# A change to a kernel

A Trainium2 kernel in raw Bass. Each change is traced through the code before it is run; then its result is given, and at the end why.

## The inputs

From the reference program:

~~~python
D_MODEL = 1024
BATCH = 1
SEQ = 1024
DEPTH = 1
DEC_BATCH = 8
DEC_SEQ = 1
PAST_LEN = 4096
PAGE_SIZE = 128
HEAD_DIM = 64
N_HEADS = D_MODEL // HEAD_DIM
MIX_WIDTH = N_HEADS * HEAD_DIM
NSA_HEADS = N_HEADS // 2
SB_HEADS = N_HEADS - NSA_HEADS
NSA_KV_HEADS = 2
NSA_GROUP = NSA_HEADS // NSA_KV_HEADS
CMP_BLOCK = 32
CMP_STRIDE = 16
CMP_HIDDEN = 2 * HEAD_DIM
SEL_BLOCK = 64
N_SEL = 16
N_LOCAL_FORCED = 2
WINDOW = 512
Q_BLOCK = 128
SEL_Q_BLOCK = 64
D_FF = ((8 * D_MODEL + 3 * 256 - 1) // (3 * 256)) * 256
ROPE_THETA = 10000.0
EPS = 1e-6
NEG = -1e30
Q_NSA_W = NSA_HEADS * HEAD_DIM
KV_NSA_W = 3 * 2 * NSA_KV_HEADS * HEAD_DIM
GATE_W = 3 * NSA_HEADS
SB_W = 3 * SB_HEADS * HEAD_DIM
OFF_KV = Q_NSA_W
OFF_GATE = OFF_KV + KV_NSA_W
OFF_SB = OFF_GATE + GATE_W
PROJ_W = OFF_SB + SB_W
kernel_name = 'hymba_nsa_stickbreaking_decode_step'
~~~

The reference program's inputs, by name, type and shape:

~~~text
x_prompt: float32 [1, 1024, 1024]
x_sample: float32 [8, 1, 1024]
cache_nsa_kv: float32 [1, 320, 128, 4, 2, 64]
cache_sb_kv: float32 [1, 320, 128, 2, 8, 64]
state_nsa_window: float32 [1, 8, 512, 2, 2, 64]
page_table: int32 [8, 32]
g_attn: float32 [1, 1024]
w_in: float32 [1, 1024, 2840]
g_q: float32 [1, 64]
g_k: float32 [1, 3, 64]
w_cmp1_k: float32 [1, 2048, 128]
w_cmp2_k: float32 [1, 128, 64]
pe_cmp_k: float32 [1, 32, 64]
w_cmp1_v: float32 [1, 2048, 128]
w_cmp2_v: float32 [1, 128, 64]
pe_cmp_v: float32 [1, 32, 64]
g_out_nsa: float32 [1, 8, 64]
g_out_sb: float32 [1, 8, 64]
w_out: float32 [1, 1024, 1024]
g_ffn: float32 [1, 1024]
w_gate_up: float32 [1, 1024, 5632]
w_down: float32 [1, 2816, 1024]
~~~

## The kernel

This version passes the check below. Parts that the changes do not touch are left out, as marked.

~~~python
import math
from contextlib import ExitStack
import numpy as np
import concourse.bass as bass
from concourse import mybir
F32 = mybir.dt.float32
F32R = mybir.dt.float32r
BF16 = mybir.dt.bfloat16
I32 = mybir.dt.int32
U32 = mybir.dt.uint32
ALU = mybir.AluOpType
ACT = mybir.ActivationFunctionType
AX = mybir.AxisListType
P = 128
D = 1024
SEQ = 1024
NB = 8
PAST = 4096
PAGE = 128
NPAGE = PAST // PAGE
# ... lines 21 to 27 left out
PROJ = 2840
KT = D // P
TILES = SEQ // P
NCP = (SEQ - 32) // 16 + 1
NCS = (PAST + 1 - 32) // 16 + 1
NBLK = PAST // 64
# ... lines 34 to 36 left out
SCALE = HD ** -0.5
COLS = [(0, 512), (512, 1024), (1024, 1304), (1304, 1816), (1816, 2328), (2328, 2840)]
GATE0, SBQ0, SBK0 = 1280, 1304, 1816
# ... lines 40 to 42 left out
def constants():
# ... lines 44 to 46 left out
    rot = np.stack([np.cos(ang), np.cos(ang), -np.sin(ang), np.sin(ang)], 1).astype(np.float32)
# ... lines 48 to 54 left out
    cmask = cmask.reshape(TILES, P, 64).transpose(1, 0, 2)
# ... lines 56 to 78 left out
    return {
        "c_rot": rot.reshape(TILES + 1, P, 128), "c_ident": np.eye(P, dtype=np.float32),
# ... lines 81 to 83 left out
def project(nc, io, g):
    with ExitStack() as ctx:
        sb = lambda n, s, t=F32: ctx.enter_context(nc.sbuf_tensor(n, s, t))
        ps = lambda n, s, t=F32: ctx.enter_context(nc.psum_tensor(n, s, t))
        sem = lambda n: g["sem"](n)
        KR, PR, NPG = 6, 4, NB * NPAGE
        g["z_s"] = io["h_s"][0:2 * P].rearrange("(p a) n -> p (a n)", p=P)
        w = sb("w_in_sb", [P, KT, PROJ])
        x = sb("x_sb", [P, 2, D])
        xT = sb("xT_sb", [P, 2, KT, P])
        pj = sb("proj_sb", [P, 2, PROJ])
        junk = sb("squares_sb", [P, D])
        ss = sb("ss_sb", [P, 2, 3])
        eps = sb("eps", [P, 1])
        graw = sb("gates_raw", [P, TILES + 1, 24])
        rot = sb("rot_sb", [P, TILES + 1, 2, HD])
        gat = sb("g_attn_col", [P, KT])
        gqk = sb("g_qk_sb", [P, 14, HD])
# ... lines 102 to 108 left out
        ts_hi = sb("turned_hi", [P, 14, P], F32R)
        ts_lo = sb("turned_lo", [P, 14, P], F32R)
        ts = sb("turned_sample", [P, 14, NB])
        zd = sb("z_all", [P, NB, NH, NPAGE])
# ... lines 113 to 118 stand in the diff
        pp = ps("pp", [P, 4, 512])
        pt = ps("pt", [P, 2, 512])
        w_loaded = [sem(f"w_loaded{c}") for c in range(6)]
        c_loaded, gat_loaded, table_loaded = sem("c_loaded"), sem("gat_loaded"), sem("table_loaded")
        x_loaded = [sem("x_loaded0"), sem("x_loaded1")]
        q_loaded = [sem("q_rows_loaded0"), sem("q_rows_loaded1")]
        k_loaded = [sem(f"key_page_loaded{r}") for r in range(KR)]
        x_rooted, x_rstd, x_turned, x_ready, eps_set = map(sem, ("x_rooted", "x_rstd", "x_turned", "x_ready", "eps_set"))
# ... lines 127 to 142 stand in the diff
                def load(n):
                    R, u = rows(n), n % 2
                    if n >= 2:
                        eng.wait_ge(x_rooted, n - 1)
                        eng.wait_ge(x_turned, 2 * (n - 1))
                    src = io["x_prompt"][0, (n - 1) * P:n * P, :] if n else io["x_sample"].rearrange("b t d -> (b t) d")
                    eng.dma_start(x[0:R, u, :], src).then_inc(x_loaded[u], 16)
                def key_page(m):
                    b, p = divmod(m, NPAGE)
                    if p == 0:
                        if b >= 2:
                            eng.wait_ge(multiplied, (b - 1) * NPAGE)
                        eng.dma_start(qb[:, b % 2], io["sbq_s"][b:b + 1, :].rearrange("o n -> (o n)").partition_broadcast(P)).then_inc(q_loaded[b % 2], 16)
                    if m >= KR:
# ... lines 157 to 187 stand in the diff
                eng.wait_ge(kv_stored, 32 * NTILE)
                eng.wait_ge(sb_stored, 16 * NTILE)
                eng.wait_ge(ts_stored, 32 * TILES)
                eng.wait_ge(sample_stored, 16)
            @block.gpsimd
            def _(eng):
                def multiply(m):
                    b, p = divmod(m, NPAGE)
                    if p == 0:
                        eng.wait_ge(q_loaded[b % 2], 16 * (b // 2) + 16)
                    eng.wait_ge(k_loaded[m % KR], 16 * (m // KR) + 16)
# ... lines 199 to 204 stand in the diff
            def _(eng):
                def square(n):
                    R, u = rows(n), n % 2
                    eng.wait_ge(x_loaded[u], 16 * (n // 2 + 1))
                    eng.drain()
                    eng.activation(junk[0:R, :], x[0:R, u, :], ACT.Square, accum_out=ss[0:R, u, 0:1])
                    if n == 0:
                        eng.wait_ge(eps_set, 1)
                    if n >= 2:
                        eng.wait_ge(x_rstd, n - 1)
                    eng.drain()
                    eng.activation(ss[0:R, u, 2:3], ss[0:R, u, 0:1], ACT.Sqrt, scale=1.0 / D, bias=eps[0:R, :]).then_inc(x_rooted, 1)
                def store_rows(n):
                    R, u, t0 = rows(n), n % 2, (n - 1) * P
                    k4 = kvo[0:R, 0:4, :].rearrange("p r e -> p (r e)")
                    k2 = kvo[0:R, 4:6, :].rearrange("p r e -> p (r e)")
                    eng.wait_ge(roped, n + 1)
                    if n >= 1:
                        eng.wait_ge(kv_stored, 32 * n)
                    rv = ro[0:R, 8:14, :].rearrange("p (r j) d -> p r (j d)", j=2)
                    kv = kvo[0:R, :, :].rearrange("p (r c) e -> p r c e", c=2)
                    pv = pj[0:R, u, 512:1280].rearrange("p (r c e) -> p r c e", r=3, c=2)
                    eng.activation(kv[:, :, 0, :], rv, ACT.Copy)
                    eng.activation(kv[:, :, 1, :], pv[:, :, 1, :], ACT.Copy).then_inc(kv_copied, 1)
# ... lines 229 to 235 stand in the diff
                    eng.wait_ge(turned_saved, 4 * n + 4)
                    if n == 0:
                        eng.dma_start(io["Ts"].rearrange("(m p) t -> p m t", p=P), ts[:, :, :], allow_slow_non_contiguous=True).then_inc(sample_stored, 16)
                        return
                    for name, part in (("T_hi", ts_hi), ("T_lo", ts_lo)):
                        eng.dma_start(io[name].rearrange("(m p) t -> p m t", p=P)[:, :, t0:t0 + P], part[:, :, :].bitcast(F32)).then_inc(ts_stored, 16)
                def round_turned(n, groups):
                    if n >= 2:
                        eng.wait_ge(ts_stored, 32 * (n - 1))
                    for b in groups:
                        eng.wait_ge(turned, 4 * n + b + 1)
                        for a, e, s in PARTS[b]:
# ... lines 248 to 276 stand in the diff
                    eng.activation(sq[0:R, 0:8, :].rearrange("p h d -> p (h d)"), pj[0:R, u, 0:512], ACT.Square)
# ... lines 278 to 287 stand in the diff
                eng.activation(g["gates"][0:NB, TILES, :], graw[0:NB, TILES, :], ACT.Sigmoid)
                store_turned(TILES)
            @block.tensor
            def _(eng):
                def x_transposes(n):
                    R, u = rows(n), n % 2
                    eng.wait_ge(x_loaded[u], 16 * (n // 2 + 1))
                    for b in range(2):
                        if n >= 1:
                            eng.wait_ge(x_ready, 2 * (n - 1) + b + 1)
                        for k in range(4):
                            mm = eng.transpose(px[:, b, k * P:k * P + R], x[0:R, u, (4 * b + k) * P:(4 * b + k + 1) * P], ident[0:R, 0:R])
                        mm.then_inc(x_turned, 1)
# ... lines 301 to 306 stand in the diff
                            eng.wait_ge(turned_saved, m - 1)
                        for k in range(4 * b, min(4 * b + 4, 14)):
                            if k < 4:
                                src = ro[0:R, 2 * k:2 * k + 2, :]
                            elif k < 6:
                                src = ro[0:R, 2 * k + 2:2 * k + 4, :]
                            else:
                                a = SBQ0 + (k - 6) * P
                                src = pj[0:R, u, a:a + P]
                            if k < 6:
# ... lines 317 to 342 stand in the diff
                def reduce(m):
                    b, p = divmod(m, NPAGE)
                    eng.wait_ge(multiplied, m + 1)
# ... lines 346 to 356 stand in the diff
                    eng.wait_ge(x_rooted, n + 1)
                    eng.reciprocal(ss[0:R, u, 1:2], ss[0:R, u, 2:3]).then_inc(x_rstd, 1)
                def rotate(n):
                    R, u = rows(n), n % 2
                    own = list(pages(n, 3))
                    eng.wait_ge(qk_squared, n + 1)
                    eng.tensor_reduce(hss[0:R, u, 0:14], sq[0:R, :, :], AX.X, ALU.add).then_inc(qk_summed, 1)
                    for m in own[0:2]:
# ... lines 365 to 371 stand in the diff
                    kk = pj[0:R, u, 512:1280].rearrange("p (r c j d) -> p r c j d", r=3, c=2, j=2)
                    eng.tensor_tensor(r1[0:R, 0:8, :], pj[0:R, u, 0:512].rearrange("p (h d) -> p h d", d=HD), rs[:, 0:8, :], ALU.mult)
                    eng.tensor_tensor(r1[0:R, 8:14, :].rearrange("p (r j) d -> p r j d", j=2), kk[:, :, 0, :, :], rs[:, 8:14, :].rearrange("p (r j) d -> p r j d", j=2), ALU.mult)
                    for m in own[2:4]:
                        reduce(m)
                    eng.drain()
                    if n == 0:
                        eng.wait_ge(c_loaded, 16 * 16)
                    eng.tensor_tensor(r1[0:R], r1[0:R], gqk[0:R], ALU.mult)
                    for m in own[4:6]:
                        reduce(m)
                    eng.drain()
                    cos, sin = (rot[0:R, n, i, :].unsqueeze(1).broadcast_to([R, 14, HD]) for i in range(2))
                    eng.tensor_tensor(ra[0:R], r1[0:R], cos, ALU.mult)
                    swapped = r1[0:R].rearrange("p h (s d) -> p h s d", s=2)[:, :, 1::-1, :]
                    eng.tensor_tensor(rb[0:R].rearrange("p h (s d) -> p h s d", s=2), swapped, sin.rearrange("p h (s d) -> p h s d", s=2), ALU.mult)
                    if n >= 1:
                        eng.wait_ge(turned, 4 * n)
                        eng.wait_ge(kv_copied, n)
                    for m in own[6:8]:
                        reduce(m)
                    eng.drain()
                    eng.tensor_tensor(ro[0:R], ra[0:R], rb[0:R], ALU.add).then_inc(roped, 1)
                def save_turned(n, groups):
                    R = rows(n)
                    if n >= 2:
                        eng.wait_ge(ts_stored, 32 * (n - 1))
                    for b in groups:
                        if n == 0:
                            eng.wait_ge(turned, b + 1)
                        else:
                            eng.wait_ge(rounded, 4 * (n - 1) + b + 1)
                        for a, e, s in PARTS[b]:
                            src = pt[:, b % 2, :].rearrange("p (k r) -> p k r", k=4)[:, a:e, 0:R]
                            out = slice(4 * b + a, 4 * b + e)
                            if n == 0:
                                ins = eng.tensor_scalar(ts[:, out, :], src, s, None, ALU.mult)
                                continue
                            ins = eng.scalar_tensor_tensor(ts_lo[:, out, :], src, s, ts_hi[:, out, :].bitcast(F32), ALU.mult, ALU.subtract)
# ... lines 411 to 431 stand in the diff
    hold = lambda n, s, t=F32: held.enter_context(nc.sbuf_tensor(n, s, t))
    g["kc"] = hold("kc_turned_d", [P, NB, NCS])
    g["vc"] = g["late"][:, 8192:10240].rearrange("p (c x d) -> p c x d", c=2, x=NB * KVH)
# ... lines 435 to 440 left out
    with ExitStack() as ctx:
        sb = lambda n, s, t=F32: ctx.enter_context(nc.sbuf_tensor(n, s, t))
        ps = lambda n, s, t=F32: ctx.enter_context(nc.psum_tensor(n, s, t))
        sem = lambda n: g["sem"](n)
        QUARTER, HALF, FIRST, BIAS = 8 * 256, 8, 127, 65
# ... lines 446 to 449 left out
        g.update({"masks": right("masks_b", [P, 3, P], BF16), "cmask": right("cmask_b", [P, TILES, 64], BF16),
# ... lines 451 to 461 left out
        px = ps("px_c", [P, 4, 512])
# ... lines 463 to 466 left out
        w_loaded = [sem("cmp_w_loaded_k"), sem("cmp_w_loaded_v")]
# ... lines 468 to 471 left out
        turned, hidden_done, gelu_done, block_done, keys_saved, values_saved = map(
            sem, ("rows_turned_s", "hidden_done", "gelu_done", "block_done", "keys_saved", "values_saved"))
        hi_saved, rest_saved, w_rounded, w_rest = map(sem, ("rows_hi_saved", "rows_rest_saved", "cmp_w_rounded", "cmp_w_rest"))
        pe_turned, cols_zeroed, pe_rounded, pe_rest, bias_saved = map(sem, ("pe_turned", "cols_zeroed", "pe_rounded", "pe_rest", "bias_saved"))
# ... lines 476 to 478 left out
        cmaskf = g["late"][:, 10624:11136].rearrange("p (t c) -> p t c", t=TILES)
        ready_for_decode, masks_loaded = sem("decode_tables_loaded"), sem("masks_loaded")
        def load_quarter(eng, who, b, h):
            for i in OWN[who]:
                page = eng.value_load(pt[0:1, bass.ds(b * NPAGE + 8 * h + i, 1)], min_val=0, max_val=NPOOL - 1)
                half = 64 * (i % 2)
                for r in range(2):
                    rows = io["cache_nsa"][bass.ds(page * 64, 64), r, 0:256].rearrange("s (v d) -> s v d", v=4)
                    eng.dma_start(pg[half:half + 64, h, i // 2, :, r, :], rows).then_inc(rows_loaded[who][h], 16)
        def load_pages(eng, who):
            def quarter(b, h):
                if not isinstance(b, int):
                    eng.wait_ge(turned, b * 16 + 4 * h - 8)
                elif h == 3:
# ... lines 493 to 501 left out
        width = lambda b, hf: BIAS + 1 if b is None else FIRST + 1
# ... lines 503 to 516 left out
        with nc.Block() as block:
# ... lines 518 to 526 left out
            def _(eng):
                for kk, s in enumerate("kv"):
                    eng.dma_start(pe[:, kk, :], io[f"pe_cmp_{s}"][0].rearrange("(m r) d -> m (r d)", r=2)).then_inc(pe_loaded, 16)
                for k in range(4):
                    for r in range(2):
                        rows = io["nsa_p"][2 * P * k:2 * P * (k + 1), 0:256].rearrange("(p r) (v d) -> r p v d", r=2, v=4)[r]
                        eng.dma_start(pg[:, 3, k, :, r, :], rows).then_inc(prompt_loaded, 16)
                eng.dma_start(pt[:, :], io["page_table"].rearrange("b (o n) -> o (b n)", o=1)).then_inc(table_ready, 16)
                for kk, s in enumerate("kv"):
                    eng.dma_start(w1[:, kk], io[f"w_cmp1_{s}"][0].rearrange("(a j p) n -> p a j n", a=2, p=P)).then_inc(w_loaded[kk], 16)
                for kk, s in enumerate("kv"):
# ... lines 538 to 545 left out
                for name, src in (("ovl", io["c_ov"]), ("selc", io["c_sel"]), ("ranks", io["c_ranks"]), ("blk", io["c_blk"]), ("pageof", io["c_pageof"]),
                                  ("own", io["c_own"]), ("pti", io["page_table"].rearrange("b n -> n b")), ("wn", io["win_new"])):
                    eng.dma_start(d[name][...], src, allow_slow_non_contiguous=True).then_inc(ready_for_decode, 16)
# ... lines 549 to 554 left out
            def _(eng):
# ... lines 556 to 559 left out
                def turn_tile(b, hf, t):
# ... lines 561 to 569 left out
                    for v in range(4):
                        src = pg[:, h, j, v, :, :].rearrange("p r d -> p (r d)")
                        mm = eng.transpose(px[:, t % 4, v * P:(v + 1) * P], src, ident[:, :])
# ... lines 573 to 629 left out
            def place(xt, b, hf, t):
                at = 16 * t + (hf if b is not None else 0)
                return xt[:, slot(b, hf), :, :, at:at + 16]
            turned_tile = lambda t: px[:, t % 4, :].rearrange("p (v c j) -> p v j c", v=4, j=8)
# ... lines 634 to 637 left out
            def _(eng):
# ... lines 639 to 641 left out
                zero(xt_hi[:, 1, :, :, FIRST + 1:FIRST + 2], 1)
                zero(xt_lo[:, 1, :, :, FIRST + 1:FIRST + 2], 1).then_inc(cols_zeroed, 1)
# ... lines 644 to 648 left out
                for kk in range(2):
                    ins = eng.tensor_tensor(pe_place(xt_lo, kk), pe_col(kk), pe_place(xt_hi, kk).bitcast(F32), ALU.subtract)
                ins.then_inc(pe_rest, 1)
# ... lines 652 to 654 left out
                def rest_of_tile(b, hf, t):
# ... lines 656 to 659 left out
                    if border:
                        eng.tensor_copy(xt_lo[:, 0, :, :, 0:1], xt_lo[:, 1, :, :, FIRST:FIRST + 1])
# ... lines 662 to 671 left out
                def save_values(b):
                    eng.wait_ge(block_done, 2 if b is None else b * 2 + 4)
                    if b is None:
                        src = pv[0:NCP, 0:256].rearrange("p (v c d) -> p v c d", v=2, c=2)[:, :, 0, :]
                        eng.tensor_copy(vcp[0:NCP, :, 0:HD], src).then_inc(values_saved, 1)
# ... lines 677 to 700 left out
            def _(eng):
                def round_w(i):
                    if i % 2 == 0:
                        eng.wait_ge(w_loaded[i // 2], 16)
                    eng.activation(w1_hi[:, i // 2, i % 2], w1[:, i // 2, i % 2], ACT.Copy).then_inc(w_rounded, 1)
                def round_tile(b, hf, t):
# ... lines 707 to 710 left out
                    if b is not None and t == 0:
                        if not (isinstance(b, int) and b == 0 and hf == 0):
                            eng.wait_ge(hidden_done, b * 4 + 2 * hf)
                        if border:
                            eng.activation(xt_hi[:, 0, :, :, 0:1], xt_hi[:, 1, :, :, FIRST:FIRST + 1].bitcast(F32), ACT.Copy)
                    eng.activation(place(xt_hi, b, hf, t), turned_tile(t), ACT.Copy).then_inc(hi_saved, 1)
                def gelu(b, hf, kk):
                    eng.wait_ge(hidden_done, kk + 1 if b is None else b * 4 + 2 * hf + kk + 3)
                    if b is None:
                        eng.wait_ge(bias_saved, kk + 1)
                        n, at, all_ = NCP, 0, NCP
                    else:
                        n, at, all_ = FIRST + hf, FIRST * hf, NCS
                        if hf == 0:
                            eng.wait_ge(block_done, b * 2 + 1 + kk)
                    src = ph[:, kk, 0:2 * width(b, hf)].rearrange("p (v c) -> p v c", v=2)[:, :, 0:n]
                    out = hid[:, kk, 0:2 * all_].rearrange("p (v c) -> p v c", v=2)[:, :, at:at + n]
                    eng.activation(out, src, ACT.Gelu_apprx_tanh, bias=peb[:, kk:kk + 1]).then_inc(gelu_done, 1)
# ... lines 729 to 737 left out
                def first():
# ... lines 739 to 743 left out
                    for kk in range(2):
                        ins = eng.activation(pe_place(xt_hi, kk), pe_col(kk), ACT.Copy)
                    ins.then_inc(pe_rounded, 1)
# ... lines 747 to 753 left out
def attend_prompt(nc, io, g):
    with ExitStack() as ctx:
        sb = lambda n, s, t=F32: ctx.enter_context(nc.sbuf_tensor(n, s, t))
        ps = lambda n, s, t=F32: ctx.enter_context(nc.psum_tensor(n, s, t))
        sem = g["sem"]
# ... lines 759 to 771 left out
        S = ps("scores", [P, 2, 1024])
        PT = ps("turned_ps", [P, 2, 512])
# ... lines 774 to 792 left out
        vx_loaded, dec_loaded, ones_set, pool_steps = map(sem, ("vx_loaded", "dec_consts_loaded", "ones_set", "pool_steps"))
# ... lines 794 to 798 left out
        qk_done, max_done, z_copied, log_done, relu_done, scan_done, logw_ready, exp_done, stick_done, turned, pv_done, out_done, steps = map(sem, names)
# ... lines 800 to 803 left out
        logged, sp_done, cum_done, logw_done, weights_done, v_used, masked, row_done, row_saved, row_stored = map(sem, names)
# ... lines 805 to 835 left out
        with nc.Block() as block:
# ... lines 837 to 895 left out
            def _(eng):
# ... lines 897 to 918 left out
                    edges = [((tiles - 1) * P, 1 if kind == "sb" else 0)]
# ... lines 920 to 933 left out
                def transposes(N, m):
                    u, t, kind, lo, tiles = BACK[m % U]
                    f = front_of(m)
                    src = prs if kind == "sb" else pr[:, f % 2]
# ... lines 938 to 950 left out
                def product(N, kv, m):
                    u, t, kind, lo, tiles = BACK[m % U]
                    base = (m // U) * G
                    for b in range(G0[m % U], G0[m % U + 1]):
                        eng.wait_ge(saved[b % 2], N * (G // 2) + (base + b) // 2 + 1)
                    if m % 4 == 0 and not (zero(N) and m == 0):
                        eng.wait_ge(out_done, N * (U // 4) + m // 4)
                    if zero(N) and m == 1:
                        eng.wait_ge(vx_loaded, 64)
                        eng.wait_ge(ones_set, 1)
                    if m % H == 3:
                        eng.wait_ge(values_loaded[u], (N if m >= 0 else N - 1) * 16 + 16)
                    for c in range(tiles):
                        if kind == "cmp":
                            l, r = prT[:, m % 2, 0, :], vcp[:, bass.ds(kv, 1), :].rearrange("p o d -> p (o d)")
                        elif kind == "sb":
                            l, r = prT[:, m % 2, c, :], vs[:, u, c, :]
                        else:
                            l, r = prT[:, m % 2, c, :], vx[:, 0 if kind == "sel" else 1, lo + c, bass.ds(kv, 1), :].rearrange("p o d -> p (o d)")
                        mm = eng.matmul(O[:, OUT[kind]:OUT[kind] + r.shape[-1]], l, r, start=c == 0, stop=c == tiles - 1)
                    mm.then_inc(pv_done, 1)
# ... lines 972 to 1012 left out
            def save_groups(eng, N, m, e):
                tiles = BACK[m % U][4]
                base, first = (m // U) * G, G0[m % U]
                for b in range(first, G0[m % U + 1]):
# ... lines 1017 to 1024 left out
                    src = PT[:, b % 2, 0:k * P].rearrange("p (c q) -> p c q", q=P)
                    if e == 0:
                        eng.tensor_copy(out, src).then_inc(saved[0], 1)
                    else:
                        eng.activation(out, src, ACT.Copy).then_inc(saved[1], 1)
            @block.scalar
            def _(eng):
# ... lines 1032 to 1065 left out
                def save_row(h):
                    eng.wait_ge(row_done, h + 1)
                    eng.wait_ge(row_stored, h * 16 + 16)
                    eng.activation(orow[:, :], DB[0:1, :], ACT.Copy).then_inc(row_saved, 1)
# ... lines 1070 to 1102 left out
            def _(eng):
# ... lines 1104 to 1119 left out
                def scan(N, s):
# ... lines 1121 to 1126 left out
                    eng.tensor_tensor_scan(rev(dd), rev(lg), rev(rl), 0.0, ALU.add, ALU.add).then_inc(scan_done, 1)
# ... lines 1128 to 1142 left out
                        eng.tensor_copy(mix[:, t:t + 4, bass.ds(h * HD + 512, HD)], raw[:, t:t + 4, OUT["sb"]:NOUT])
# ... lines 1144 to 1200 left out
def attend_new(nc, io, g):
    with ExitStack() as ctx:
        sb = lambda n, s, t=F32: ctx.enter_context(nc.sbuf_tensor(n, s, t))
        sem = lambda n: g["sem"](n)
        X, ROWS, NG = NB * KVH, 64, NSEL - 2
        HB, HALF = NB // 2, 32
# ... lines 1207 to 1224 left out
        R, Q1, Q2 = (late[:, a:a + 512].rearrange("p (x j) -> p x j", j=NBLK) for a in (10240, 10752, 2560))
# ... lines 1226 to 1235 left out
        ps = ctx.enter_context(nc.psum_tensor("dec_ps", [P, 8, 512], F32))
# ... lines 1237 to 1239 left out
        SC, PT, RB, ID = ps[0:ROWS, 0], ps[:, 1], ps[:, 2], ps[:, 3]
# ... lines 1241 to 1246 left out
        (q_spread, pt_set, cmp_scored, cmp_max, cmp_exped, cmp_probs, cmp_turned, cmp_saved, outer_done, base_done,
         rows_done, oh_done, ids_done, ids_set, k_turned, k_saved, new_turned, new_saved, win_scored, win_max, win_exped,
         win_turned, win_saved, sel_scored, sel_max, sel_exped, sel_turned, sel_saved, o_done, o_read, o_ready, o_stored, outs_stored) = map(sem, names)
# ... lines 1250 to 1256 left out
        def forced(eng, b):
            for half, n in ((0, 0), (1, NPAGE - 1)):
                page = eng.value_load(pt[0:1, b * NPAGE + n:b * NPAGE + n + 1], min_val=0, max_val=NPOOL - 1)
                src = cache[bass.ds(page, 1), 64 * half:64 * half + 64, 256:512].rearrange("o s e -> (o s) e")
                eng.dma_start(kv[64 * half:64 * half + 64, b, 0, :], src).then_inc(forced_loaded[b], 16)
        def gather(eng, e, bs):
# ... lines 1263 to 1265 left out
            for i, (b, j, z) in enumerate(todo):
# ... lines 1267 to 1269 left out
                src = io["cache_blocks"][bass.ds(here, 1)].rearrange("o s u d -> (o s) u d")[:, 4 + j:8:2, :]
                h, c = 64 * (z % 2), 1 + z // 2
                dst = kv[h:h + 64, b, c, :].rearrange("p (u j d) -> p u j d", u=2, j=2)[:, :, j, :]
                eng.dma_start(dst, src).then_inc(sel_loaded[b][e], 16)
        with nc.Block() as block:
            @block.sync
            def _(eng):
# ... lines 1277 to 1287 left out
                for i, (dst, src) in enumerate(((out_rows(0), o[:, 0, :]), (out_rows(2), o[:, 1, :]),
                                                (out_rows(1)[0:HALF], o_sel[:, 0, :]), (out_rows(1)[HALF:ROWS], o_sel[:, 1, :]))):
                    eng.wait_ge(o_ready, i + 1)
                    eng.dma_start(dst, src).then_inc(o_stored, 16)
# ... lines 1292 to 1434 left out
            def _(eng):
# ... lines 1436 to 1444 left out
                for j in range(KVH):
                    for b in range(NB):
                        ins = eng.tensor_copy(qb[64 * j:64 * j + 64, b, 8 * b + 4 * j:8 * b + 4 * j + 4], qT[64 * j:64 * j + 64, :, b])
# ... lines 1448 to 1467 left out
                for c in range(2):
                    ins = eng.tensor_tensor(outer[:, c], pS[:, c, :].unsqueeze(2).broadcast_to([P, X, NBLK]), ovl[:, c, :].unsqueeze(1).broadcast_to([P, X, NBLK]), ALU.mult)
# ... lines 1470 to 1494 left out
                def save_out(i, denominator):
# ... lines 1496 to 1498 left out
                    ins = eng.tensor_reduce(o[:, i, :], om.rearrange("p x d -> p d x"), AX.X, ALU.add)
                    if denominator is not None:
                        eng.reciprocal(st[:, denominator, 2:3], st[:, denominator, 1:2])
                        eng.drain()
                        ins = eng.tensor_scalar(o[:, i, :], o[:, i, :], st[:, denominator, 2:3], None, ALU.mult)
# ... lines 1504 to 1555 left out
def mix_out(nc, io, g):
    with ExitStack() as ctx:
        sb = lambda n, s, t=F32: ctx.enter_context(nc.sbuf_tensor(n, s, t))
        ps = lambda n, s, t=F32: ctx.enter_context(nc.psum_tensor(n, s, t))
        sem = lambda n: g["sem"](n)
        NTILE = TILES + 1
        rows = lambda n: P if n < TILES else NB
# ... lines 1563 to 1567 left out
        RAW = 2
# ... lines 1569 to 1577 left out
        ss = sb("h_ss", [P, 2, 3])
# ... lines 1579 to 1583 left out
        px = ps("px2", [P, 2, 512])
        py = ps("py2", [P, 2, 512])
        ph = ps("ph2", [P, 2, 2, 512])
        gout_loaded, gffn_loaded, dec_loaded, eps_set = map(sem, ("g_out_loaded", "g_ffn_loaded", "dec_loaded", "eps_set2"))
        w_loaded = [sem(f"w_out_loaded{r}") for r in range(RAW)]
# ... lines 1589 to 1593 left out
        mix_ready, squared, summed, rooted16, normed, turned, mT_saved, projected, h_done, h_rooted, h_normed, h_turned, h_saved = map(sem, names)
# ... lines 1595 to 1602 left out
                def load_w(k):
                    if k >= RAW:
                        eng.wait_ge(w_rest, k - RAW + 1)
                    eng.dma_start(raw[:, k % RAW], wv[:, k]).then_inc(w_loaded[k % RAW], 16)
# ... lines 1607 to 1797 left out
def swiglu(nc, io, g):
    NF, NC, CW, KH = DFF // P, 3, TOK // 3, KT // 2
    NTILE = TILES + 1
    rows = lambda n: P if n < TILES else NB
    with ExitStack() as ctx:
        sb = lambda n, s, t=F32: ctx.enter_context(nc.sbuf_tensor(n, s, t))
# ... lines 1804 to 1806 left out
        QW = D // 4
        wd_raw = late[:, 0:2 * NF * QW].rearrange("p (u f n) -> p u f n", u=2, f=NF)
        wd_loaded = [g["sem"](f"wd_loaded{q}") for q in range(4)]
        wdv = io["w_down"][0].rearrange("(f p) (q n) -> q p f n", p=P, q=4)
        with ExitStack() as c2:
            sem = lambda n: g["sem"](n)
# ... lines 1813 to 1819 left out
            pg = c2.enter_context(nc.psum_tensor("pg", [P, 2, NC, 512], F32))
# ... lines 1821 to 1916 left out
        with ExitStack() as c2:
            sem = lambda n: g["sem"](n)
            py = c2.enter_context(nc.psum_tensor("py3", [P, 4, 512], F32))
            HF = NF // 2
# ... lines 1921 to 1924 left out
            hr = c2.enter_context(nc.sbuf_tensor("h_back", [P, 4, QW], F32))
# ... lines 1926 to 1931 left out
            CG = 4
# ... lines 1933 to 2031 left out
def build(nc, io):
    with ExitStack() as ctx:
        sb = lambda n, s, t=F32: ctx.enter_context(nc.sbuf_tensor(n, s, t))
        taken = []
        def new_sem(name):
            taken.append(nc.alloc_semaphore(name))
# ... lines 2038 to 2043 left out
        g = {"sem": new_sem, "ident": sb("ident", [P, P]), "gates": sb("gates", [P, TILES + 1, 24])}
# ... lines 2045 to 2071 left out
    arrays, io = {}, {}
# ... lines 2073 to 2077 left out
        io[name] = nc.dram_tensor("in_" + name, a.shape, mybir.dt.from_np(a.dtype), kind="ExternalInput").ap()
    for name, a in constants().items():
        arrays[name] = np.ascontiguousarray(a)
        io[name] = nc.dram_tensor(name, a.shape, F32, kind="ExternalInput").ap()
# ... lines 2082 to 2084 left out
        io[n] = flat(outs[n])
# ... lines 2086 to 2093 left out
        io[part] = scratch(part, (NT * HD, SEQ))
# ... lines 2095 to 2109 left out
~~~

## The check

Each version is built for the chip and then run in the instruction-level simulator with its race detector on. The run must end, and the outputs must be finite and agree with the reference within bounds. A version can fail by a data race, a semaphore race, a deadlock, NaN or inf, wrong values, a read of memory that it has not written, or a refusal by the build. The simulator fills memory that was never written with NaN and refuses most reads of bytes that still belong to an earlier tile.

## Change 1, to the kernel above

~~~diff
--- before.py
+++ after.py
@@ -113,6 +113,7 @@
         kr = sb("key_pages", [P, KR, 512])
         prod = sb("key_products", [P, PR, 512])
         qb = sb("sb_q_rows", [P, 2, 512])
+        xTs = sb("x_sample_turned", [P, KT, NB])
         sbq = qb[0:NB, 1, :]
         table = sb("page_row", [1, NPG], I32)
         px = ps("px", [P, 2, 512])
@@ -127,16 +128,18 @@
         proj_done, proj_saved = map(sem, ("proj_done", "proj_saved"))
         qk_squared, qk_summed, qk_rooted, roped, kv_copied = map(sem, ("qk_squared", "qk_summed", "qk_rooted", "roped", "kv_copied"))
         turned, turned_saved, sbq_scaled, sbq_stored = map(sem, ("turned", "turned_saved", "sbq_scaled", "sbq_stored"))
-        multiplied, reduced, rounded = map(sem, ("keys_multiplied", "keys_reduced", "turned_rounded"))
+        multiplied, reduced, rounded, summed = map(sem, ("keys_multiplied", "keys_reduced", "turned_rounded", "sample_summed"))
         PARTS = ([(0, 4, SCALE)], [(0, 2, 1.0), (2, 4, SCALE)], [(0, 2, SCALE), (2, 4, 1.0)], [(0, 2, 1.0)])
         kv_stored, sb_stored, ts_stored, sample_stored, z_stored = map(sem, ("kv_stored", "sb_stored", "ts_stored", "sample_stored", "z_stored"))
         NTILE = TILES + 1
         COLS = [(SBQ0, SBK0), (0, 512), (512, 1024), (1024, 1304), (1816, 2328), (2328, 2840)]
         rows = lambda n: P if n else NB
         ident = g["ident"]
-        PAGES = [(0, 0, 0, 8)] + [(8, 7, 8, 8)] * TILES
-        FIRST = [[sum(map(sum, PAGES[:n])) + sum(PAGES[n][:k]) for k in range(5)] for n in range(NTILE)]
+        PAGES = [(4, 6, 6, 8, 2), (0, 0, 0, 8, 4), (4, 0, 0, 8, 6)] + [(6, 6, 6, 8, 6)] * (TILES - 3)
+        PAGES.append((8, 7, 8, 8, NPG - sum(map(sum, PAGES)) - 31))
+        FIRST = [[sum(map(sum, PAGES[:n])) + sum(PAGES[n][:k]) for k in range(6)] for n in range(NTILE)]
         pages = lambda n, k: range(FIRST[n][k], FIRST[n][k + 1])
+        at = lambda n, c: 2 * c + n if n < 2 else 6 * n + c
         with nc.Block() as block:
             @block.sync
             def _(eng):
@@ -157,31 +160,26 @@
                         eng.wait_ge(multiplied, m - KR + 1)
                     page = eng.value_load(table[0:1, m:m + 1], min_val=0, max_val=NPOOL - 1)
                     eng.dma_start(kr[:, m % KR], io["cache_sb"][bass.ds(page * P, P), 0, :]).then_inc(k_loaded[m % KR], 16)
+                def load_w(c):
+                    a, b = COLS[c]
+                    eng.dma_start(w[:, :, a:b], wv[:, :, a:b]).then_inc(w_loaded[c], 16)
                 load(0)
                 eng.dma_start(gat[:, :], io["g_attn"].rearrange("a (k p) -> p (a k)", p=P), allow_slow_non_contiguous=True).then_inc(gat_loaded, 16)
                 wv = io["w_in"][0].rearrange("(k p) n -> p k n", p=P)
-                for c, (a, b) in enumerate(COLS):
-                    eng.dma_start(w[:, :, a:b], wv[:, :, a:b]).then_inc(w_loaded[c], 16)
-                    if c == 2:
-                        load(1)
+                load_w(0)
+                load(1)
                 eng.dma_start(table[:, :], io["page_table"].rearrange("b (o n) -> o (b n)", o=1)).then_inc(table_loaded, 16)
-                for h in range(8):
-                    eng.dma_start(gqk[:, h, :], io["g_q"][0].partition_broadcast(P)).then_inc(c_loaded, 16)
-                for r in range(3):
-                    for j in range(2):
-                        eng.dma_start(gqk[:, 8 + 2 * r + j, :], io["g_k"][0, r].partition_broadcast(P)).then_inc(c_loaded, 16)
-                eng.dma_start(rot[:, 0], io["c_rot"][TILES].rearrange("p (a e) -> p a e", a=2)).then_inc(c_loaded, 16)
-                eng.dma_start(rot[:, 1:NTILE], io["c_rot"][0:TILES].rearrange("n p (a e) -> p n a e", a=2)).then_inc(c_loaded, 16)
+                load_w(1)
+                load_w(2)
                 eng.wait_ge(table_loaded, 16)
                 eng.wait_ge(sbq_stored, 16)
-                for n in range(NTILE):
-                    for m in pages(n, 0):
-                        key_page(m)
-                    if n + 2 < NTILE:
-                        load(n + 2)
-                    for k in (1, 2, 3):
-                        for m in pages(n, k):
-                            key_page(m)
+                for m in range(NPG):
+                    key_page(m)
+                    if m in (2, 5, 8):
+                        load_w(m // 3 + 3)
+                    for n in range(2, NTILE):
+                        if m == (10 if n == 2 else FIRST[n - 1][1]):
+                            load(n)
                 eng.wait_ge(reduced, NPG)
                 eng.dma_start(g["z_s"], zd[:, :, :, :].rearrange("p b h n -> p (b h n)")).then_inc(z_stored, 16)
                 eng.wait_ge(z_stored, 16)
@@ -199,6 +197,13 @@
                     if m >= PR:
                         eng.wait_ge(reduced, m - PR + 1)
                     eng.tensor_tensor(prod[:, m % PR], kr[:, m % KR], qb[:, b % 2], ALU.mult).then_inc(multiplied, 1)
+                for h in range(8):
+                    eng.dma_start(gqk[:, h, :], io["g_q"][0].partition_broadcast(P)).then_inc(c_loaded, 16)
+                for r in range(3):
+                    for j in range(2):
+                        eng.dma_start(gqk[:, 8 + 2 * r + j, :], io["g_k"][0, r].partition_broadcast(P)).then_inc(c_loaded, 16)
+                eng.dma_start(rot[:, 0], io["c_rot"][TILES].rearrange("p (a e) -> p a e", a=2)).then_inc(c_loaded, 16)
+                eng.dma_start(rot[:, 1:NTILE], io["c_rot"][0:TILES].rearrange("n p (a e) -> p n a e", a=2)).then_inc(c_loaded, 16)
                 for m in range(NPG):
                     multiply(m)
             @block.scalar
@@ -229,7 +234,7 @@
                     eng.wait_ge(kv_copied, n + 1)
                     eng.dma_start(io["nsa_p"][t0:t0 + R, :] if n else io["nsa_s"], k4).then_inc(kv_stored, 16)
                     eng.dma_start(io["win_p"][t0:t0 + R, :] if n else io["win_new"], k2).then_inc(kv_stored, 16)
-                    eng.wait_ge(proj_saved, 6 * n + 6)
+                    eng.wait_ge(proj_saved, at(n, 5) + 1)
                     eng.dma_start(io["sb_p"][t0:t0 + R, :] if n else io["sb_s"], pj[0:R, u, SBK0:PROJ]).then_inc(sb_stored, 16)
                 def store_turned(n):
                     t0 = (n - 1) * P
@@ -248,29 +253,28 @@
                             src = pt[:, b % 2, :].rearrange("p (k r) -> p k r", k=4)[:, a:e, :]
                             ins = eng.activation(ts_hi[:, 4 * b + a:4 * b + e, :], src, ACT.Copy, scale=s)
                         ins.then_inc(rounded, 1)
-                square(0)
-                for n in range(NTILE):
-                    R, u = rows(n), n % 2
-                    if n + 1 < NTILE:
-                        square(n + 1)
-                    for c, (a, b) in enumerate(COLS):
-                        if n >= 2 and c == 0:
+                def save(n, c):
+                    R, u, (a, b) = rows(n), n % 2, COLS[c]
+                    if c == 0:
+                        if n >= 2:
                             eng.wait_ge(sb_stored, 16 * (n - 1))
                             eng.wait_ge(turned, 4 * (n - 1))
                             eng.wait_ge(roped, n - 1)
-                        if c == 0:
-                            eng.wait_ge(x_rstd, n + 1)
-                        eng.wait_ge(proj_done, 6 * n + c + 1)
-                        eng.activation(pj[0:R, u, a:b], pp[0:R, (6 * n + c) % 4, 0:b - a], ACT.Copy, scale=ss[0:R, u, 1:2]).then_inc(proj_saved, 1)
-                        if n == 0 and c == 0:
-                            eng.drain()
-                            eng.activation(sbq, pj[0:R, u, SBQ0:SBK0], ACT.Copy, scale=SCALE).then_inc(sbq_scaled, 1)
-                            eng.wait_ge(sbq_scaled, 1)
-                            eng.dma_start(io["sbq_s"], sbq).then_inc(sbq_stored, 16)
-                        if n >= 2 and c in (3, 4):
-                            round_turned(n - 1, (0, 1) if c == 3 else (2, 3))
-                        if n >= 1 and c == 3:
-                            store_rows(n - 1)
+                        eng.wait_ge(x_rstd, n + 1)
+                    if n == 0:
+                        eng.wait_ge(summed, c + 1)
+                        src = pj[0:R, u, a:b]
+                    else:
+                        eng.wait_ge(proj_done, at(n, c) + 1)
+                        src = pp[0:R, at(n, c) % 4, 0:b - a]
+                    eng.activation(pj[0:R, u, a:b], src, ACT.Copy, scale=ss[0:R, u, 1:2]).then_inc(proj_saved, 1)
+                    if n == 0 and c == 0:
+                        eng.drain()
+                        eng.activation(sbq, pj[0:R, u, SBQ0:SBK0], ACT.Copy, scale=SCALE).then_inc(sbq_scaled, 1)
+                        eng.wait_ge(sbq_scaled, 1)
+                        eng.dma_start(io["sbq_s"], sbq).then_inc(sbq_stored, 16)
+                def square_heads(n):
+                    R, u = rows(n), n % 2
                     eng.drain()
                     if n >= 1:
                         eng.wait_ge(roped, n)
@@ -278,10 +282,46 @@
                     kk = pj[0:R, u, 512:1280].rearrange("p (r c e) -> p r c e", r=3, c=2)[:, :, 0, :]
                     eng.activation(sq[0:R, 8:14, :].rearrange("p (r j) d -> p r (j d)", j=2), kk, ACT.Square).then_inc(qk_squared, 1)
                     eng.activation(graw[0:R, (n - 1) % NTILE, :], pj[0:R, u, GATE0:GATE0 + 24], ACT.Copy)
+                def root_heads(n):
+                    R, u = rows(n), n % 2
                     eng.wait_ge(qk_summed, n + 1)
                     eng.activation(hss[0:R, u, 0:14], hss[0:R, u, 0:14], ACT.Sqrt, scale=1.0 / HD, bias=eps[0:R, :]).then_inc(qk_rooted, 1)
-                    if n >= 1:
-                        store_turned(n - 1)
+                square(0)
+                save(0, 0)
+                square(1)
+                save(1, 0)
+                for c in range(1, 6):
+                    save(0, c)
+                    save(1, c)
+                    if c == 3:
+                        square_heads(0)
+                        root_heads(0)
+                square(2)
+                square_heads(1)
+                store_rows(0)
+                root_heads(1)
+                for n in range(2, NTILE):
+                    if n + 1 < NTILE:
+                        square(n + 1)
+                    for c in range(6):
+                        save(n, c)
+                        if n == 2:
+                            if c == 0:
+                                store_turned(0)
+                            if c in (2, 3):
+                                round_turned(1, (0, 1) if c == 2 else (2, 3))
+                            if c == 4:
+                                store_rows(1)
+                        else:
+                            if c in (1, 2):
+                                round_turned(n - 1, (0, 1) if c == 1 else (2, 3))
+                            if c == 4:
+                                store_rows(n - 1)
+                        if c == 3:
+                            square_heads(n)
+                            root_heads(n)
+                        if c == 5:
+                            store_turned(n - 1)
                 round_turned(TILES, range(4))
                 store_rows(TILES)
                 eng.activation(g["gates"][:, 0:TILES, :], graw[:, 0:TILES, :], ACT.Sigmoid)
@@ -301,6 +341,7 @@
                 def head_transposes(n, groups):
                     R, u = rows(n), n % 2
                     eng.wait_ge(roped, n + 1)
+                    eng.wait_ge(proj_saved, at(n, 4) + 1)
                     for b in groups:
                         m = 4 * n + b
                         if m >= 2:
@@ -317,26 +358,41 @@
                                 src = src.rearrange("p h d -> p (h d)")
                             mm = eng.transpose(pt[:, m % 2, (k % 4) * P:(k % 4) * P + R], src, ident[0:R, 0:R])
                         mm.then_inc(turned, 1)
-                for n in range(NTILE):
-                    R, u = rows(n), n % 2
-                    x_transposes(n) if n == 0 else None
-                    for c, (a, b) in enumerate(COLS):
-                        m = 6 * n + c
-                        if c == 0:
-                            eng.wait_ge(x_ready, 2 * n + 2)
+                def product(n, c):
+                    R, u, (a, b), m = rows(n), n % 2, COLS[c], at(n, c)
+                    if c == 0:
+                        eng.wait_ge(x_ready, 2 * n + 2)
+                    if n == 0:
+                        eng.wait_ge(w_loaded[c], 16)
+                    if m >= 4:
+                        eng.wait_ge(proj_saved, m - 3)
+                    for k in range(KT):
+                        if n == 0:
+                            r0 = 32 * (k % 4)
+                            mm = eng.matmul(pp[r0:r0 + NB, m % 4, 0:b - a], xTs[:, k, :], w[:, k, a:b], start=k < 4, stop=k >= 4)
+                        else:
+                            mm = eng.matmul(pp[0:R, m % 4, 0:b - a], xT[:, u, k, 0:R], w[:, k, a:b], start=(k == 0), stop=(k == KT - 1))
+                    mm.then_inc(proj_done, 1)
+                x_transposes(0)
+                for c in range(6):
+                    product(0, c)
+                    if c == 0:
+                        x_transposes(1)
+                    if c == 5:
+                        x_transposes(2)
+                    product(1, c)
+                for n in range(2, NTILE):
+                    for c in range(6):
+                        if n == 2:
+                            if c == 0:
+                                head_transposes(0, range(4))
+                            if c in (2, 3):
+                                head_transposes(1, (0, 1) if c == 2 else (2, 3))
+                        elif c in (1, 2):
+                            head_transposes(n - 1, (0, 1) if c == 1 else (2, 3))
                         if c == 4 and n + 1 < NTILE:
                             x_transposes(n + 1)
-                        if c == 4 and n >= 1:
-                            head_transposes(n - 1, (0, 1))
-                        if c == 5 and n >= 1:
-                            head_transposes(n - 1, (2, 3))
-                        if n == 0:
-                            eng.wait_ge(w_loaded[c], 16)
-                        if m >= 4:
-                            eng.wait_ge(proj_saved, m - 3)
-                        for k in range(KT):
-                            mm = eng.matmul(pp[0:R, m % 4, 0:b - a], xT[:, u, k, 0:R], w[:, k, a:b], start=(k == 0), stop=(k == KT - 1))
-                        mm.then_inc(proj_done, 1)
+                        product(n, c)
                 head_transposes(TILES, range(4))
             @block.vector
             def _(eng):
@@ -346,11 +402,12 @@
                     eng.tensor_reduce(zd[:, b, :, NPAGE - 1 - p], prod[:, m % PR].rearrange("p (h d) -> p h d", h=NH), AX.X, ALU.add).then_inc(reduced, 1)
                 def save_xT(n):
                     R, u = rows(n), n % 2
-                    if n >= 2:
+                    if n >= 3:
                         eng.wait_ge(proj_done, 6 * (n - 1))
                     for b in range(2):
                         eng.wait_ge(x_turned, 2 * n + b + 1)
-                        eng.tensor_tensor(xT[:, u, 4 * b:4 * b + 4, 0:R], px[:, b, :].rearrange("p (k r) -> p k r", k=4)[:, :, 0:R],
+                        out = xT[:, u, 4 * b:4 * b + 4, :] if n else xTs[:, 4 * b:4 * b + 4, :]
+                        eng.tensor_tensor(out, px[:, b, :].rearrange("p (k r) -> p k r", k=4)[:, :, 0:R],
                                           gat[:, 4 * b:4 * b + 4].to_broadcast([P, 4, R]), ALU.mult).then_inc(x_ready, 1)
                 def row_rstd(n):
                     R, u = rows(n), n % 2
@@ -365,7 +422,7 @@
                         reduce(m)
                     eng.wait_ge(qk_rooted, n + 1)
                     eng.reciprocal(hss[0:R, u, 0:14], hss[0:R, u, 0:14])
-                    if n + 1 < NTILE:
+                    if 1 <= n < TILES:
                         row_rstd(n + 1)
                     eng.drain()
                     rs = hss[0:R, u, 0:14].to_broadcast([R, 14, HD])
@@ -411,21 +468,53 @@
                         ins.then_inc(turned_saved, 1)
                 eng.memset(eps[:, :], EPS).then_inc(eps_set, 1)
                 eng.wait_ge(gat_loaded, 16)
+                def reduce_all(n, k):
+                    for m in pages(n, k):
+                        reduce(m)
+                def sum_sample(c):
+                    (a, b), bank = COLS[c], at(0, c) % 4
+                    out = pj[0:NB, 0, a:b]
+                    eng.wait_ge(proj_done, at(0, c) + 1)
+                    eng.tensor_copy(out, pp[0:NB, bank, 0:b - a])
+                    for r in range(1, 4):
+                        eng.drain()
+                        ins = eng.tensor_tensor(out, pp[32 * r:32 * r + NB, bank, 0:b - a], out, ALU.add)
+                    ins.then_inc(summed, 1)
                 save_xT(0)
                 row_rstd(0)
-                for n in range(NTILE):
-                    for k in (0, 1):
-                        for m in pages(n, k):
-                            reduce(m)
+                sum_sample(0)
+                save_xT(1)
+                row_rstd(1)
+                sum_sample(1)
+                reduce_all(0, 0)
+                sum_sample(2)
+                reduce_all(0, 1)
+                sum_sample(3)
+                reduce_all(0, 2)
+                sum_sample(4)
+                rotate(0)
+                sum_sample(5)
+                save_xT(2)
+                reduce_all(0, 4)
+                save_turned(0, range(4))
+                rotate(1)
+                save_turned(1, (0, 1))
+                reduce_all(1, 4)
+                save_turned(1, (2, 3))
+                reduce_all(2, 0)
+                save_xT(3)
+                rotate(2)
+                reduce_all(2, 4)
+                for n in range(3, NTILE):
+                    reduce_all(n, 0)
+                    save_turned(n - 1, (0, 1))
+                    reduce_all(n, 1)
+                    save_turned(n - 1, (2, 3))
+                    reduce_all(n, 2)
                     if n + 1 < NTILE:
                         save_xT(n + 1)
-                    if n >= 1:
-                        save_turned(n - 1, (0, 1))
-                    for m in pages(n, 2):
-                        reduce(m)
-                    if n >= 1:
-                        save_turned(n - 1, (2, 3))
                     rotate(n)
+                    reduce_all(n, 4)
                 save_turned(TILES, range(4))
 def compress(nc, io, g):
     held = g["held"] = ExitStack()
~~~

### Trace

1. The diff, hunk by hunk.
 - Tensors: a new SBUF tensor `xTs` [128, 8, 8] F32.
 - Names: a new semaphore `summed`. `PAGES` gets five groups per tile, and `at(n, c)` numbers the products.
 - Sync: `load_w`, with w and x loads placed among the key pages. The `c_loaded` DMAs move to gpsimd.
 - Scalar: `save`, `square_heads` and `root_heads`, with tiles 0 and 1 interleaved.
 - Tensor: `product`, which sends tile 0 to four 32-partition quadrants of a `pp` bank. `head_transposes` gains a `proj_saved` wait.
 - Vector: `xT`/`xTs` selection, `sum_sample` and a new main order.

2. Page table. The rows of `PAGES` sum to 26, 12, 18, five of 32, and the last has 8+7+8+8+(256-216-31=9)=40, for a total of 256. FIRST[0]=[0,4,10,16,24,26], FIRST[1]=[26,26,26,26,34,38], FIRST[2]=[38,42,42,42,50,56], FIRST[3] starts at 56 and FIRST[8] at 216. Vector reduces 0-3, 4-9, 10-15, rotate(0) 16-23, 24-25, rotate(1) 26-33, 34-37, 38-41, rotate(2) 42-49, 50-55, then all groups of tiles 3 to 8. Each page is reduced once and in order. Group 3 has 8 pages in every row, which fits `own[6:8]`.

3. Product numbering. Tensor issues (0,0),(1,0),(0,1),(1,1)...(0,5),(1,5), so m = 0..11, and `at(2,0)`=12. Scalar saves in the same order, so `proj_done` and `proj_saved` both count by `at`. Bank m%4 is rewritten after `proj_saved >= m-3`. For the sample that save follows `summed >= c+1`, so vector's PSUM reads are finished too. Example: m=4, bank 0, waits `proj_saved` 1, after `summed` 1. No bank conflict there.

4. Sample matmul. k=0..3 have `start` at partitions 0, 32, 64, 96; k=4..7 accumulate on the same quadrants. Does one `start` clear another group's bits? The Trainium skill's PSUM page says that a zero region is bank × written quadrants and that groups in different quadrants of one bank are independent. M=8 stays within one quadrant. Each quadrant sums two k's, and the four together give all eight. The increment rides on k=7 only; the TensorE page states that matmuls complete in program order even when tiles overlap, so it covers all quadrants. Start partition 96 is among the legal column positions 0/32/64/96 there.

5. `sum_sample`. `tensor_copy` from pp[0:8] into pj[0:8,0,a:b], then three adds, each with one PSUM input at 32r and one SBUF input at 0. Only one input is PSUM, and the quadrant rule concerns two SBUF inputs. A `drain` precedes each add, so the read-after-write is closed, and the last add raises `summed`. Only partitions 32r..32r+7 are read, which the matmul wrote. Scalar then scales in place after `summed`, and `x_rstd` is waited for at c=0. Nothing else reads those columns earlier.

6. `xTs` and `xT`. `save_xT(0)` fills all of `xTs` before `x_ready` 2. `save_xT(2)` now writes xT[:,0] with no wait; is there an earlier reader? Tile 0 reads `xTs`, so none. `save_xT(3)` waits `proj_done` 12, after all tile 1 products (up to m=11). `save_xT(4)` waits 18, after m=17, tile 2's last.

7. Row statistics. `row_rstd(0)` and `(1)` are called outright, and rotate(1..7) gives 2..8. `row_rstd(2)` overwrites ss[:,0,1:2] after `x_rooted` 3; square(2) sits on scalar behind all saves of tiles 0 and 1 and drains. square(3) likewise follows the saves of tile 1. Closed.

8. Start-up order, looking for a cycle.
 - sum_sample(0) needs product(0,0), which needs load_w(0) and save_xT(0). save(0,0) then issues the `sbq` store, which releases sync's key pages.
 - row_rstd(1) needs square(1), after save(0,0), which needs only `summed` 1 and `x_rstd` 1.
 - sum_sample(1) needs `proj_done` 3: product(1,0) has `x_ready` 4 from save_xT(1).
 - load_w(3), (4), (5) follow pages 2, 5, 8. key_page(8) needs `multiplied` 3, available without any reduction.
 - sum_sample(3) needs m=6 and `proj_saved` 3, that is save(0,1) and `summed` 2.
 - sum_sample(4) needs m=8, `proj_saved` 5, save(0,2). Scalar then stands at root_heads(0) until rotate(0) raises `qk_summed` 1, which comes next on vector.
 - sum_sample(5) needs m=10 and `proj_saved` 7, save(0,3), before that block. Closed.

9. Can square(2) starve rotate(1)? Load(2) comes after key_page(10), which needs `multiplied` 5 and hence `reduced` 1. Its own waits are `x_rooted` 1 and `x_turned` 2. Scalar then runs square_heads(1) (`roped` 1), store_rows(0) (`kv_copied` 1, `proj_saved` 11) and root_heads(1). rotate(1) waits `turned` 4: head_transposes(0) precedes product(2,0), and save_turned(0) precedes rotate(1) on vector. product(1,5) in front of them needs x_transposes(2), with `x_ready` 4 and load(2). Closed.

10. Tightest load: load(3) at m=42. Vector halts at save_turned(1,(0,1)) with `reduced` 34, until scalar passes square(3), which needs load(3). key_page(42) needs `multiplied` 37, so multiply(36), which needs `reduced` 33. 34 is enough, by one page. Load(4) at 62 needs `reduced` 53; vector halts with 62. Load(5) at 94 needs 85; vector halts with 94.

11. Tile 2. round_turned(1,(0,1)) follows save(2,2), whose product follows head_transposes(1,(0,1)): `turned` 5, 6, with `turned_saved` 4 already there. Groups 2, 3 follow at c=3. x_transposes(3) at c=4 has `x_ready` 6 and gives save_xT(3), then rotate(2) raises `qk_summed` 3 and frees root_heads(2). store_rows(1) at c=4 gives `kv_copied` 2 to rotate(2).

12. Middle and end. At n=3, head_transposes(2,(0,1)) has `roped` 3 and `proj_saved` 17; round_turned(2) has `ts_stored` 32 from store_turned(1) at the end of n=2. At n=8 nothing loads, `row_rstd` is skipped, store_turned(7) makes `ts_stored` reach 224 as round_turned(8) asks, and the final counts 32*9, 16*9, 32*8 are met.

13. Moved reads. head_transposes reads pj columns 1304..2327 (c=0 and c=4), and `at(n,4)+1` covers both. square_heads after c=3 reads columns below 1304, all saved by c=1..3, behind its `drain`. The sb store reads 1816..2839, covered by `at(n,5)+1`. save(2,0) over pj[:,0] waits `sb_stored` 16, `turned` 4 and `roped` 1.

14. `c_loaded`: 8+6+2 = 16 DMAs on gpsimd, 256 in all, matching `16 * 16`. They do not depend on multiplies. `xTs` adds 256 bytes per partition; the SBUF total cannot be formed because allocations are left out.

15. Weighing. No race, cycle or unwritten read was found. The riskiest new access is vector's read of four quadrants of a `pp` bank while tensor continues; `eng.wait_ge(proj_done, at(0, c) + 1)` and tensor's `proj_saved` wait, which stands behind `summed`, close it. The closest count is load(3), which clears by one page. What remains is the builder's view of four interleaved F32 column groups. The forecast is a pass.

Verdict before the run: it passes the check (chance of passing: 83 in 100).

### Result

The version passed the check. It also gave the right result on a Trainium2 chip.

## Why change 1 passed

A near version failed with a data race:

~~~text
RaceCondition: Single-core race (core 0)
READ(proj_sb) without proper synchronization with prior op WRITE(proj_sb) which is Activation instruction #19, but this READ is only synchronized with Activation instructions through #18.
Prior Instruction I-5301 : ACT Activation wait:S[sample_summed]>=5 out=[dt.float32@proj_sb_set+1816:[[5680, 8], [1, 512]]] in=[dt.float32@proj_sb_set+1816:[[5680, 8], [1, 512]], 0, dt.float32@ss_sb_set+1:[[6, 8], [1, 1]], 0] func=ActivationFunctionType.Copy  update:S[proj_saved]++1
[cut]
~~~

From that version to this one:

~~~diff
--- before.py
+++ after.py
@@ -136,5 +136,5 @@
         rows = lambda n: P if n else NB
         ident = g["ident"]
-        PAGES = [(4, 6, 6, 8, 2), (0, 4, 4, 8, 0), (0, 0, 0, 8, 6)] + [(6, 6, 6, 8, 6)] * (TILES - 3)
+        PAGES = [(4, 6, 6, 8, 2), (0, 0, 0, 8, 4), (4, 0, 0, 8, 6)] + [(6, 6, 6, 8, 6)] * (TILES - 3)
         PAGES.append((8, 7, 8, 8, NPG - sum(map(sum, PAGES)) - 31))
         FIRST = [[sum(map(sum, PAGES[:n])) + sum(PAGES[n][:k]) for k in range(6)] for n in range(NTILE)]
@@ -299,4 +299,5 @@
                 square(2)
                 square_heads(1)
+                store_rows(0)
                 root_heads(1)
                 for n in range(2, NTILE):
@@ -307,5 +308,4 @@
                         if n == 2:
                             if c == 0:
-                                store_rows(0)
                                 store_turned(0)
                             if c in (2, 3):
@@ -342,4 +342,5 @@
                     R, u = rows(n), n % 2
                     eng.wait_ge(roped, n + 1)
+                    eng.wait_ge(proj_saved, at(n, 4) + 1)
                     for b in groups:
                         m = 4 * n + b
@@ -499,7 +500,7 @@
                 rotate(1)
                 save_turned(1, (0, 1))
-                reduce_all(1, 1)
+                reduce_all(1, 4)
                 save_turned(1, (2, 3))
-                reduce_all(1, 2)
+                reduce_all(2, 0)
                 save_xT(3)
                 rotate(2)
~~~

The easiest place to break is tile 0's head transposes. They read `pj` from `SBQ0` to column 2327, so they need both save(0,0) and save(0,4), which writes 1816..2327. The change moves `square_heads(0)` and `root_heads(0)` to after c=3, so `roped` 1 no longer implies save(0,4). Tensor's last `proj_saved` wait ahead of `head_transposes(0)`, in product(1,5), is for 8 (m=11), which ends at save(1,3); save(0,4) is the ninth save.

`eng.wait_ge(proj_saved, at(n, 4) + 1)` asks for 9 and closes this. The near version lacks that line. Its message names exactly this write: `proj_sb` at 1816, width 512, waiting for `sample_summed` 5. The reader is cut off, but the only other later reader of tile 0's columns there, the `sb_s` store, waits for `proj_saved` 11 in both versions, which leaves the tensor transpose. The Activation instruction just ahead of that save is `root_heads(0)`, which fits "through #18", the point that `roped` covers.

In the kernel before the change, `qk_squared` came after all six saves, so `roped` covered the read.

The deciding rule comes from the code and the message: a wait covers only the writes ahead of the increment it counts.

The trace in hindsight. The forecast was right. Step 13 decided it: "`at(n,4)+1` covers both". It names the columns and the two saves, and the near version's message concerns the second of them. Step 15 ranked the four-quadrant PSUM reads as riskiest; the near run failed at the `pj` read that step 13 had closed. The recounted numbers agree: 216 + 31 + 9 = 256 pages, load(3) needing `reduced` 33 against 34, `ts_stored` 224. The pass settles the doubt left in step 15 about the builder's view of the interleaved column groups, and step 14's unformed SBUF total; the right result on the chip supports the quadrant rule of step 4.

To carry over. When a change moves a signalling step ahead of some of the writes it used to follow, list every reader that relied on that signal and count whether another wait still reaches the last write it reads.
